# A change to a kernel

A Trainium2 kernel in raw Bass. Each change is traced through the code before it is run; then its result is given, and at the end why.

## The inputs

From the reference program:

~~~python
D_MODEL = 1024
BATCH = 1
SEQ = 256
DEPTH = 1
PLE_DIM = 256
SGU_CHUNK = 128
SGU_GROUPS = 8
SGU_WIDTH = D_MODEL
SGU_GROUP_DIM = SGU_WIDTH // SGU_GROUPS
ATT_HEADS = 16
HEAD_DIM = 64
ATT_WIDTH = ATT_HEADS * HEAD_DIM
MOBA_BLOCK = 256
MOBA_TOPK = 3
Q_CHUNK = 64
REL_BUCKETS = 32
REL_MAX_DIST = 1024
D_FF = 4 * D_MODEL
EPS = 1e-6
SPLITS = (SGU_WIDTH, SGU_WIDTH, ATT_WIDTH, ATT_WIDTH, ATT_WIDTH, D_MODEL, D_MODEL)
IN_COLS = sum(SPLITS)
_gather_blocks = jax.vmap(jax.vmap(lambda blocks, idx: blocks[idx]))
SSD_HEAD_DIM = 64
D_SSD = D_MODEL
SSD_HEADS = D_SSD // SSD_HEAD_DIM
SSD_GROUPS = 2
SSD_STATE = 128
CONV_K = 4
SSD_CHUNK = 128
CONV_CH = D_SSD + 2 * SSD_GROUPS * SSD_STATE
ATTN_HEAD_DIM = 64
D_ATTN = D_MODEL
ATTN_Q_HEADS = D_ATTN // ATTN_HEAD_DIM
ATTN_KV_HEADS = 2
Q_PER_KV = ATTN_Q_HEADS // ATTN_KV_HEADS
D_KV = ATTN_KV_HEADS * ATTN_HEAD_DIM
WINDOW = 128
ATTN_SCALE = ATTN_HEAD_DIM ** -0.5
D_MIX = D_SSD + D_ATTN
MOE_GROUPS = 8
TOP_K = 2
def setup_inputs(seed=0):
    out = dict(first_inputs(seed))
    for name, value in second_inputs(seed + 1).items():
        if name != "x":
            out[name + "_2"] = value
    return out
def setup_inputs(seed=0):
    import zlib
    import numpy as np
    out = dict(_drawn_inputs(seed))
    spreads = {}
    factors = {'ln_v_g': 3.988,
     'ln_v_b': 6.666,
     'norm_ple_g': 5.083,
     'conv_b_2': 2.727,
     'd_skip_2': 6.491,
     'ssd_norm_2': 3.778,
     'attn_sinks_2': 5.111,
     'attn_norm_2': 2.793,
     'norm_ffn_2': 4.178,
     'norm_final_2': 2.818}
    for name, (base, spread) in spreads.items():
        noise = np.random.default_rng([zlib.crc32(name.encode()), seed]).standard_normal(out[name].shape)
        drawn = base * np.exp(spread * noise) if base else spread * noise
        out[name] = __import__('jax').numpy.asarray(drawn.astype(out[name].dtype))
    for name, factor in factors.items():
        out[name] = (out[name] * factor).astype(out[name].dtype)
    return out
~~~

## The kernel

This version passes the check below. Parts that the changes do not touch are left out, as marked.

~~~python
from contextlib import ExitStack
import math
import numpy as np
import concourse.bass as bass
from concourse import mybir
F32 = mybir.dt.float32
F32R = mybir.dt.float32r
I32 = mybir.dt.int32
ALU = mybir.AluOpType
ACT = mybir.ActivationFunctionType
AX_X = mybir.AxisListType.X
P = 128
D = 1024
S = 256
MT = S // P
# ... lines 16 to 36 left out
PANELS = ([("v", 0), ("v", 1), ("u", 0), ("u", 1), ("q", 0), ("q", 1), ("k", 0), ("k", 1),
# ... lines 38 to 40 left out
          + [("xbc", 0), ("q2", 0), ("q2", 1), ("kv2", 0), ("xbc", 1), ("xbc", 2), ("z", 0), ("z", 1)]
          + [("wo2", 2), ("wo2", 3), ("wo2", 0), ("wo2", 1)])
NP = len(PANELS)
AT = {panel: p for p, panel in enumerate(PANELS)}
EMPTIED_BY = {"v": "aa", "u": "aa", "q": "ad", "k": "ad", "va": "ad", "gb": "aa", "ga": "aa", "wo": "dd",
              "ff1": "aa", "ff2": "", "pp": "", "pg": "aa", "q2": "ad", "kv2": "da", "xbc": "ad",
# ... lines 47 to 60 left out
def program(nc, x_in, p_in, norm_mix_g, w_in, w_sgu, b_sgu, ln_v_g, ln_v_b, rel_bias, w_out, norm_ffn_g,
# ... lines 62 to 67 left out
    def panel_source(kind, j):
# ... lines 69 to 80 left out
        at = {"z": 0, "xbc": D, "q2": 2576, "kv2": 3600}[kind]
        return columns(w_in_2, at + 512 * j, 256 if kind == "kv2" else 512)
    with ExitStack() as ctx:
# ... lines 84 to 121 left out
        stats = sb("stats", [P, 16])
# ... lines 123 to 135 left out
        def rows_area(n):
            return area(n).rearrange("p (m c) -> p m c", m=MT)
        def cols_area(n, tiles=KT):
            return area(n, tiles * S // 2048).rearrange("p (k t) -> p k t", k=tiles)
        xn = rows_area(9)
        v_rows, uT, qT, kT, va, sgaT, sgbT = (rows_area(0), cols_area(1), cols_area(2), cols_area(3),
                                             rows_area(4), cols_area(5), cols_area(6))
# ... lines 143 to 149 left out
        ln_vecs = rows_area(4)
        hid = area(9)
        final_g = area(8)[:, 0:D]
        xg = rows_area(7)
        p_rows = area(8)[:, 1024:1536].rearrange("p (m c) -> p m c", m=MT)
        pT_hi, pT_lo = hid_hi[:, 0:2, :], hid_lo[:, 0:2, :]
        p_proj = rows_area(9)
        gate_rows = rows_area(5)
        q2T, xraw, xc, sz = (cols_area(0), area(1, 2)[:, 0:CT * (S + TAPS - 1)].rearrange("p (c t) -> p c t", c=CT),
                             area(3, 2)[:, 0:CT * S].rearrange("p (c t) -> p c t", c=CT), rows_area(5))
        scale_row = area(6)[:, 0:S]
        xtok, xdt, y, att = rows_area(6), rows_area(7), rows_area(8), rows_area(9)
# ... lines 162 to 170 left out
        t_all = rows_area(1)
        gains = rows_area(5)
# ... lines 173 to 205 left out
        xn_a, xn_d, turned, hT_a, hT_d = sem("xn_by_scalar"), sem("xn_by_vector"), sem("turned"), sem("hT_by_scalar"), sem("hT_by_vector")
# ... lines 207 to 212 left out
        merged, x_ready, hid_squared, hid_rounded, hid_ready = (sem("merged"), sem("x_ready"), sem("hid_squared"),
# ... lines 214 to 247 left out
            def link(ins):
                count[0] += 1
                ins.then_inc(step, 1)
                eng.wait_ge(step, count[0])
# ... lines 252 to 275 left out
        T_MIX, T_MERGED, T_FFN, T_PLE, T_MIX2, T_ATT, T_SSD, T_FFN2 = range(8)
# ... lines 277 to 279 left out
        BESIDE_2 = (("xbc", 1), ("xbc", 2), ("z", 0), ("z", 1))
        FIRST, SECOND = pair_of(AT["z", 0]), pair_of(AT["z", 1])
        X_MLP, X_PLE, X_OUT1, X_MIX2, X_MOE = 4, 8, 10, 14, 18
# ... lines 283 to 402 left out
        def _(pool):
# ... lines 404 to 431 left out
            for half in range(2):
                at = slice(512 * half, 512 * half + 512)
                pool.wait_ge(x_ready, X_MLP + 2 * half + 2)
# ... lines 435 to 440 left out
            for m in range(MT):
                nc.gpsimd.tensor_scalar(x[:, m, :], xg[:, m, :], stats[:, 8 + m:9 + m], 1.0, ALU.mult, ALU.mult).then_inc(x_ready, 1)
            nc.gpsimd.memset(xraw[:, :, 0:TAPS - 1], 0.0).then_inc(pads_zero, 1)
            pool.wait_ge(row_ready, 1)
            for j in range(3):
                pool.wait_ge(emptied_a, emptied("a", AT["xbc", j]))
# ... lines 447 to 457 left out
            for half in range(2):
                pool.wait_ge(x_ready, X_OUT1 + 2 * half + 2)
# ... lines 460 to 465 left out
        def _(act):
# ... lines 467 to 487 left out
            def turn(t, places=range(4)):
                _, gain = TURNS[t]
                for b in places:
                    act.wait_ge(turned, turns_before(t) + b + 1)
                    for k in (2 * b, 2 * b + 1):
                        psum = turn_bank(t, b)[:, S * (k % 2):S * (k % 2) + S]
                        last = act_((hT if t == T_FFN2 else h_hi)[:, k, :], psum, ACT.Copy, scale=col(gain, k) if gain else 1.0)
                    last.then_inc(hT_a, 1)
            def split(*halves):
                for q in halves:
                    act.wait_ge(landed[q % RAW], 16 * (q // RAW + 1))
                    if q >= 4:
                        act.wait_ge(panel_done, q // 2 - 1)
                    for source, hi, _ in pieces(q):
                        last = act_(hi, source, ACT.Copy)
                    last.then_inc(w_rounded, 1)
            def split_panel(p):
                split(2 * p, 2 * p + 1)
            def empty(kind, j):
                p = AT[kind, j]
                act.wait_ge(panel_done, p + 1)
                for b, engine in enumerate(EMPTIED_BY[kind]):
# ... lines 510 to 539 left out
                    elif kind == "xbc":
# ... lines 541 to 566 left out
            def round_merged(n, first, last_one, groups):
                act.wait_ge(merged, n)
                act_(merged_hi[:, first:last_one, :], sgbT[:, first:last_one, :], ACT.Copy, scale=0.5).then_inc(hT_a, groups)
# ... lines 570 to 600 left out
            split_panel(1)
            for kind, j in (("v", 0), ("v", 1), ("u", 0)):
                empty(kind, j)
                split_panel(AT[kind, j] + 2)
            act.wait_ge(v_mean, 1)
            act_(stats[:, 14:16], stats[:, 14:16], ACT.Sqrt).then_inc(v_root, 1)
            for kind, j in (("u", 1), ("q", 0), ("q", 1), ("k", 0), ("k", 1), ("va", 0), ("va", 1)):
                empty(kind, j)
                if (kind, j) != ("va", 1):
                    split_panel(AT[kind, j] + 2)
            for j in range(KT):
                if j:
                    pair_turned(j - 1)
                if j % 2:
                    empty(*(("gb", 0), ("ga", 0), ("gb", 1), ("ga", 1))[j // 2])
                head_exp(2 * j)
                head_exp(2 * j + 1)
                for q in SPLIT_BESIDE[j]:
                    split(2 * AT["ga", 0] + q)
                if j == 4:
                    round_merged(1, 0, 4, 2)
                if j == 7:
                    round_merged(2, 4, 6, 1)
            pair_turned(KT - 1)
            split(2 * AT["wo", 1] + 1)
            round_merged(3, 6, 8, 1)
            split(2 * AT["ff1", 0])
            turn(T_FFN, (0, 1))
            split(2 * AT["ff1", 0] + 1)
            turn(T_FFN, (2, 3))
            split(2 * AT["ff1", 1])
            load_roots()
            act.wait_ge(emptied_d, emptied("d", AT["wo", 1]))
            sum_squares(x, D, xn)
            split(2 * AT["ff1", 1] + 1)
            norm(None, MT)
            act.wait_ge(rstd_ready, norms[0])
            for j in range(8):
                empty("ff1", j)
                split_panel(AT["ff1", j] + 2)
                hidden(j)
            for j in (2, 3, 4):
                split_panel(AT["ff2", j])
            act.wait_ge(p_turned, 1)
            act_(pT_hi.rearrange("p k t -> p (k t)"), banks[0][:, :], ACT.Copy).then_inc(pT_rounded, 1)
            for p in (AT["ff2", 5], AT["pp", 0], AT["ff2", 6]):
                split_panel(p)
            act.wait_ge(panel_done, AT["pp", 0] + 1)
            for half in range(2):
                for m in range(MT):
                    act_(p_proj[:, m, 512 * half:512 * half + 512], banks[2 * half + m][:, :], ACT.Copy).then_inc(p_kept, 1)
            split_panel(AT["ff2", 7])
            split(2 * AT["pg", 0])
            turn(T_PLE, (0, 1))
            split(2 * AT["pg", 0] + 1)
            turn(T_PLE, (2, 3))
            split(2 * AT["pg", 1])
            norm_x(x_ready, X_MLP, rows_area(3))
            split(2 * AT["pg", 1] + 1)
            act.wait_ge(dtw_loaded, 16)
# ... lines 661 to 669 stand in the diff
            load_roots()
            act.wait_ge(x_ready, X_PLE)
            sum_squares(x, D, rows_area(3))
            act.wait_ge(xg_ready, 2)
            sum_squares(xg, D, rows_area(2), 2)
            split(2 * AT["q2", 0] + 1)
            norms[0] += 2
            act.wait_ge(mean_ready, norms[0])
            act_(stats[:, 4:8], stats[:, 4:8], ACT.Sqrt).then_inc(root_ready, 2)
            act.wait_ge(rstd_ready, norms[0])
            for kind, j in (("xbc", 0), ("q2", 0)):
                empty(kind, j)
                split_panel(AT[kind, j] + 2)
            act.wait_ge(dt_in, 1)
            act_(dts[:, 2], dts[:, 1], ACT.Exp, scale=-1.0).then_inc(dt_exp, 1)
            act.wait_ge(heads_loaded, 64)
            act_(heads4[:, 1, :], heads4[:, 1, :], ACT.Exp).then_inc(w_exp, 1)
            act.wait_ge(dt_in, 2)
            act_(dts[:, 4], dts[:, 3], ACT.Ln).then_inc(dt_log, 1)
            empty("q2", 1)
            split_panel(AT["xbc", 1])
            empty("kv2", 0)
            for step in range(HEADS):
                head_exp(HEADS + step)
                if step >= 1:
                    head_turned(HEADS + step - 1)
                if step >= 2:
                    head_scaled(HEADS + step - 2)
                if step == 3:
                    act.wait_ge(sums_ready, 1)
                    act_(dts[:, 8], dts[:, 6], ACT.Exp)
                    act_(dts[:, 9, 0], dts[:, 7, 0], ACT.Exp).then_inc(end_exp, 1)
                if step % 4 == 3 and step < HEADS - 1:
                    empty(*BESIDE_2[step // 4])
                if step in SPLIT_AT:
                    split(2 * AT["xbc", 2] + SPLIT_AT.index(step))
            def conv_silu(j):
                act.wait_ge(conv_ready, 4 * j + 4)
                part = xc[:, 4 * j:4 * j + 4, :].rearrange("p c t -> p (c t)")
                act_(part, part, ACT.Silu).then_inc(xc_ready, 1)
            conv_silu(2)
            head_turned(2 * HEADS - 1)
            head_scaled(2 * HEADS - 2)
            turn(T_ATT, (0, 1))
            conv_silu(0)
            head_scaled(2 * HEADS - 1)
            conv_silu(1)
            empty("z", 1)
            for b in (1, 3):
                act.wait_ge(x_turned, b + 1)
                act_(xtok[:, b // 2, 512:1024], x_turn_bank(b)[:, :], ACT.Copy).then_inc(xtok_a, 1)
            act.wait_ge(emptied_a, emptied("a", AT["z", 1]))
            act_(sz[:, :, 0:512], sz[:, :, 0:512], ACT.Silu).then_inc(z_ready, 1)
            turn(T_ATT, (2, 3))
            def segments(n):
                m, q = n // 4, n % 4
                act.wait_ge(seg_made, n + 1)
                if m:
                    act.wait_ge(diag_made, m)
                for h in range(4):
                    last = act_(decay[:, 4 * q + h, :], banks[FIRST + n % 2][:, P * h:P * h + P], ACT.Relu,
                                bias=dts[:, 6, m, 4 * q + h:4 * q + h + 1], scale=-1.0)
                last.then_inc(seg_ready_a, 1)
            def decay_exps(*places):
                for n in places:
                    act.wait_ge(seg_ready_a if n % 2 else seg_ready_d, n // 2 + 1)
                    part = decay[:, 4 * (n % 4):4 * (n % 4) + 4, :].rearrange("p h l -> p (h l)")
                    act_(part, part, ACT.Exp, scale=-1.0 if n % 2 else 1.0).then_inc(decay_exp, 1)
            segments(1)
            decay_exps(0, 1)
            split(2 * AT["wo2", 3])
            segments(3)
            decay_exps(2, 3)
            split(2 * AT["wo2", 3] + 1)
            act.wait_ge(heads_kept, 2 * HEADS)
            act_(rows_area(0)[:, 0, :], att[:, 0, :], ACT.Square, accum_out=stats[:, 0:1]).then_inc(squares, 1)
            split(2 * AT["wo2", 0])
            act.wait_ge(state_made, 1)
            for g in range(SSD_G):
                last = act_(state[:, 512 * g:512 * g + 512], banks[FIRST + g][:, :], ACT.Copy)
            last.then_inc(state_ready, 1)
            segments(5)
            decay_exps(4, 5)
            segments(7)
            decay_exps(6, 7)
            load_roots()
            norms[0] += 1
            act.wait_ge(mean_ready, norms[0])
            act_(stats[:, 4:6], stats[:, 4:6], ACT.Sqrt).then_inc(root_ready, 1)
            act.wait_ge(rstd_ready, norms[0])
            for m, g in ((0, 0), (0, 1), (1, 0)):
                act.wait_ge(y_gated, m + 1)
                part = slice(512 * g, 512 * g + 512)
                last = act_(xtok[:, m, part], y[:, m, part], ACT.Square, accum_out=stats[:, 2 * m + g:2 * m + g + 1])
            last.then_inc(squares, 1)
            turn(T_SSD, (0, 1))
            split(2 * AT["wo2", 0] + 1)
            turn(T_SSD, (2, 3))
            split(2 * AT["wo2", 1])
            norm(T_SSD, 4)
            split(2 * AT["wo2", 1] + 1)
# ... lines 771 to 777 stand in the diff
            last.then_inc(squares, 1)
            norm(T_FFN2, MT)
            act.wait_ge(rstd_ready, norms[0])
            for m in range(MT):
                last = act_(diagonals[:, m, :], ident[:, :], ACT.Copy, scale=stats[:, 8 + m:9 + m])
            last.then_inc(t_rounded, 1)
            for m in range(MT):
                act.wait_ge(t_made, 3 + m)
                act_(t_hi[:, m, :], t_all[:, m, :], ACT.Copy, scale=stats[:, 8 + m:9 + m]).then_inc(t_rounded, 1)
            for n in range(2 * MT):
                act.wait_ge(left_made, n + 1)
                act_(t_lo[:, n // 2, 512 * (n % 2):512 * (n % 2) + 512], banks[LEFT[n]][:, :], ACT.Copy).then_inc(t_ready, 1)
            act.wait_ge(route_max, 1)
            act_(step_exp, steps, ACT.Exp)
            act_(group_exp, from_top, ACT.Exp).then_inc(route_exp, 1)
            def gather(couple, half, bank=0):
                act.wait_ge(gathered, 4 * couple + 2 * half + 1)
                act_(xeT[:, 4 * half:4 * half + 2].rearrange("p k o s -> p (k o s)"), banks[bank][:, :], ACT.Copy).then_inc(xe_a, 1)
            def experts(couple, odd, first=False, last=False):
                i = 2 * couple + odd
                closing = odd and last
                act.wait_ge(gated, 2 * i + 2)
                act_(h_e[:, :], banks[2][:, :], ACT.Silu).then_inc(silu_ready, 1)
                if odd and not last:
                    gather(couple + 1, 0)
                act.wait_ge(he_turned, i + 1)
                act_(heT[:, :, :].rearrange("p c s -> p (c s)"), banks[2][:, :], ACT.Copy).then_inc(heT_ready, 1)
                act.wait_ge(put_turned, i + 1)
                if not first:
                    act.wait_ge(ye_d, i)
                act_(gates_seen[:, :], banks[3][:, 0:S], ACT.Copy, accum_out=gate_of_slot).then_inc(gate_kept, 1)
                if odd and not last:
                    gather(couple + 1, 1)
                act.wait_ge(gate_kept, i + 1)
                for half in range(2):
                    if closing and half == 0:
                        act.wait_ge(half_downed, couple + 1)
                    else:
                        act.wait_ge(downed, 2 * i + 2)
                    act_(y_hi[:, 512 * half:512 * half + 512], banks[half][:, :], ACT.Copy, scale=gate_of_slot).then_inc(ye_a, 1)
            gather(0, 0)
            gather(0, 1, 2)
            experts(0, 0, first=True)
            experts(0, 1)
            act.wait_ge(marks_done, 1)
            fullest = act.value_load(count_i[0:1, NE:NE + 1], min_val=0, max_val=S)
            with act.Fori(1, PAIRS // 2 - 1) as j:
                experts(j, 0)
                experts(j, 1)
            experts(PAIRS // 2 - 1, 0)
            experts(PAIRS // 2 - 1, 1, last=True)
            with act.If(fullest > SLOTS):
                with act.Fori(1, PASSES) as r:
                    gather(r * (PAIRS // 2), 0)
                    gather(r * (PAIRS // 2), 1, 2)
                    with act.Fori(0, PAIRS // 2 - 1) as j:
                        experts(r * (PAIRS // 2) + j, 0)
                        experts(r * (PAIRS // 2) + j, 1)
                    experts(r * (PAIRS // 2) + (PAIRS // 2 - 1), 0)
# ... lines 837 to 846 left out
        def _(pe):
# ... lines 848 to 860 left out
            def hT_ready(t, k=KT - 1):
                pe.wait_ge(hT_d, 4 * t + k // 2 + 1)
# ... lines 863 to 869 left out
            def quarter(kind, j, c, fresh=None):
# ... lines 871 to 876 left out
                if kind in ("u", "q", "k", "ga", "gb", "q2", "ff1", "xbc"):
# ... lines 878 to 1013 left out
            for j in range(8):
# ... lines 1015 to 1033 left out
                for k in range(KT):
                    if k % 4 == 0:
                        pe.wait_ge(w_ready, 2 * p + k // 4 + 1)
                    if j == 7 and k == 4:
                        pe.wait_ge(p_kept, 4)
                        pe.wait_ge(x_ready, 2)
# ... lines 1040 to 1047 left out
            pe.wait_ge(x_ready, X_MLP)
# ... lines 1049 to 1056 left out
            pe.wait_ge(x_ready, X_MLP + 2)
# ... lines 1058 to 1060 left out
            part("xbc", 0, 0, (0, 1))
            pe.wait_ge(x_ready, X_PLE)
            turn(T_MIX2, (2, 3))
            part("xbc", 0, 0, (2, 3))
            hT_ready(T_MIX2)
            part("xbc", 0, 1, range(4))
# ... lines 1067 to 1170 left out
                    last = mm(banks[SECOND + n // 8][:, DH * (n % 8):DH * (n % 8) + DH], decay[:, n, :],
                              xdt[:, m, DH * n:DH * n + DH], start=True, stop=True)
                last.then_inc(diag_made, 1)
            def segments(*places):
                for n in places:
                    m, q = n // 4, n % 4
                    if n >= 2:
                        pe.wait_ge(seg_ready_a if n % 2 else seg_ready_d, n // 2)
                    for i in range(4):
                        last = mm(banks[FIRST + n % 2][:, P * i:P * i + P], a[:, m, 4 * q + i:4 * q + i + 1].to_broadcast([P, P]),
                                  upper[:, :], start=True, stop=True)
                    last.then_inc(seg_made, 1)
            segments(0, 1)
            project_out(2, True, True, (2,), fresh=T_ATT)
            segments(2)
            project_out(2, True, True, (3,), fresh=T_ATT)
            segments(3)
            pe.wait_ge(b_ready, 1)
            project_out(3, True, True, (0,))
            diagonal(0)
            pe.wait_ge(xde_ready, 1)
            pe.wait_ge(seg_ready_a, 2)
            pe.wait_ge(seg_ready_d, 2)
            for g in range(SSD_G):
                last = mm(banks[FIRST + g][:, :], b_tok[:, g, :], xde[:, 512 * g:512 * g + 512], start=True, stop=True)
            last.then_inc(state_made, 1)
            project_out(3, True, True, (1,))
            pe.wait_ge(state_ready, 1)
            segments(4, 5)
            pe.wait_ge(diag_taken, 2)
            for g in range(SSD_G):
                last = mm(banks[SECOND + g][:, :], xc[:, 10 + g, P:S], state[:, 512 * g:512 * g + 512], start=True, stop=True)
            last.then_inc(off_made, 1)
            segments(6, 7)
            project_out(3, True, True, (2,))
            diagonal(1)
            project_out(3, True, True, (3,))
            def project_state(j, group, fresh=None):
                p = AT["wo2", j]
                pe.wait_ge(w_ready, 2 * p + group + 1)
                for k in range(4 * group, 4 * group + 4):
                    if fresh is not None and k % 2 == 0:
                        hT_ready(fresh, k)
                    for m in range(MT):
                        ins = product(banks[4 + 2 * m + group][:, :], h, (every, k, slice(P * m, P * m + P)),
                                      parts(p), (every, k, every), k % 4 == 0, k % 4 == 3)
                ins.then_inc(half_projected, 1)
            pe.wait_ge(y_gated, 2)
            turn(T_SSD, (0, 1))
            pe.wait_ge(y_gated, 3)
            turn(T_SSD, (2, 3))
            pe.wait_ge(att_added, 2)
            project_state(0, 0, T_SSD)
            pe.wait_ge(att_added, 4)
            project_state(0, 1, T_SSD)
            pe.wait_ge(half_added, 2)
            project_state(1, 0)
            pe.wait_ge(x_ready, X_OUT1 + 2)
            turn(T_FFN2, (0, 1))
# ... lines 1230 to 1239 stand in the diff
            pe.wait_ge(x_ready, X_MIX2)
            turn(T_FFN2, (2, 3))
            route(1).then_inc(routed, 1)
            def keep_rows(*places):
                for b in places:
                    last = mm(banks[4 + b][:, :], ident[:, :], x[:, b // 2, 512 * (b % 2):512 * (b % 2) + 512], start=True, stop=False)
                return last
            keep_rows(0, 1)
            pe.wait_ge(flags_made, 3)
            pe.wait_ge(t_rounded, 1)
            for m in range(MT):
                pe.wait_ge(t_made, 3 + m)
                for half in range(2):
                    part, bank = slice(512 * half, 512 * half + 512), banks[LEFT[2 * m + half]]
                    if (m, half) == (0, 1):
                        pe.wait_ge(logits_kept, 1)
                    if (m, half) == (1, 1):
                        pe.wait_ge(t_ready, 1)
                    mm(bank[:, :], diagonals[:, m, :], t_all[:, m, part], start=True, stop=False)
                    if half == 0:
                        pe.wait_ge(t_rounded, m + 2)
                    mm(bank[:, :], minus_ident[:, :], t_hi[:, m, part], start=False, stop=True).then_inc(left_made, 1)
            pe.wait_ge(marks_ready, 1)
            ranks = banks[3]
            mm(ranks[:, 0:NE], above_b, marks[:, 0, :], start=True, stop=True)
            mm(ranks[:, NE:2 * NE], ones_b, marks[:, 0, :], start=True, stop=False)
            mm(ranks[:, NE:2 * NE], above_b, marks[:, 1, :], start=False, stop=True)
            mm(ranks[:, 2 * NE:3 * NE], ones_b, marks[:, 0, :], start=True, stop=False)
            mm(ranks[:, 2 * NE:3 * NE], ones_b, marks[:, 1, :], start=False, stop=True).then_inc(ranks_made, 1)
            def gather(couple, half, first_bank=0):
                for b in range(2):
                    for k in range(4 * half + 2 * b, 4 * half + 2 * b + 2):
                        for m in range(MT):
                            for t in (t_hi, t_lo):
                                last = mm(banks[first_bank + b][:, S * (k % 2):S * (k % 2) + S], t[:, m, P * k:P * k + P],
                                          pick_r[:, m, :, :].rearrange("p e s -> p (e s)"),
                                          start=(m == 0 and t is t_hi), stop=(m == 1 and t is t_lo))
                    last.then_inc(gathered, 1)
            reopened = [False]
            def scatter_half(half, m, closing=False):
                for y in (y_hi, y_lo):
                    last = mm(banks[4 + 2 * m + half][:, :], put[:, m, :], y[:, 512 * half:512 * half + 512],
                              start=False, stop=closing and y is y_lo, skip_group_check=reopened[0])
                return last
            def scatter():
                for m in range(MT):
                    for half in range(2):
                        last = scatter_half(half, m)
                last.then_inc(scattered, 1)
            def last_scatter(final):
                pe.wait_ge(put_ready, 2 * final + 2)
                pe.wait_ge(ye_a, 4 * final + 3)
                pe.wait_ge(half_rounded, final + 1)
                for m in range(MT):
                    last = scatter_half(0, m, True)
                last.then_inc(half_scattered, 1)
                pe.wait_ge(ye_a, 4 * final + 4)
                pe.wait_ge(ye_d, 2 * final + 2)
# ... lines 1298 to 1398 left out
        def _(dve):
# ... lines 1400 to 1419 left out
            def turn(t, places=range(4)):
                _, gain = TURNS[t]
                for b in places:
                    if t == T_FFN2:
                        dve.wait_ge(turned, turns_before(t) + b + 1)
                    else:
                        dve.wait_ge(hT_a, 4 * t + b + 1)
                    for k in (2 * b, 2 * b + 1):
                        psum = turn_bank(t, b)[:, S * (k % 2):S * (k % 2) + S]
                        if t == T_FFN2:
# ... lines 1430 to 1434 left out
                    last.then_inc(hT_d, 1)
            def split(*halves):
                for q in halves:
                    dve.wait_ge(w_rounded, q + 1)
                    for source, hi, lo in pieces(q):
                        last = tt(lo, source, hi, ALU.subtract)
                    last.then_inc(w_ready, 1)
            def split_panel(p):
                split(2 * p, 2 * p + 1)
            def hidden(j, next_split):
# ... lines 1445 to 1448 left out
                split_panel(next_split)
# ... lines 1450 to 1455 left out
            def empty(kind, j):
                p = AT[kind, j]
                dve.wait_ge(panel_done, p + 1)
                for b, engine in enumerate(EMPTIED_BY[kind]):
# ... lines 1460 to 1473 left out
                    elif kind == "xbc":
# ... lines 1475 to 1517 left out
            def split_merged(first, last_one, groups):
                dve.wait_ge(hT_a, 4 * T_MERGED + last_one // 2)
                tiles = slice(first, last_one)
                flat = lambda v: v[:, tiles, :].rearrange("p k t -> p (k t)")
                stt(flat(merged_lo), flat(sgbT), 0.5, flat(merged_hi), ALU.mult, ALU.subtract).then_inc(hT_d, groups)
# ... lines 1523 to 1536 left out
            for b in range(4):
                dve.wait_ge(hT_a, 4 * T_MIX + b + 1)
# ... lines 1539 to 1543 left out
            split_panel(1)
# ... lines 1545 to 1549 left out
            split_panel(AT["u", 0])
            dve.wait_ge(emptied_a, emptied("a", AT["v", 1]))
            for m in range(MT):
# ... lines 1553 to 1558 left out
                if m == 0:
                    split_panel(AT["u", 1])
            ts(stats[:, 14:16], stats[:, 14:16], 1.0 / D, EPS, ALU.mult, ALU.add).then_inc(v_mean, 1)
            split_panel(AT["q", 0])
# ... lines 1563 to 1569 left out
            split_panel(AT["q", 1])
            for j in range(2):
                empty("q", j)
                split_panel(AT["q", j] + 2)
# ... lines 1574 to 1581 left out
            for kind in ("k", "va"):
                for j in range(2):
                    empty(kind, j)
                    if (kind, j) != ("va", 1):
                        split_panel(AT[kind, j] + 2)
# ... lines 1587 to 1596 left out
                if j == 3:
                    gate_mixed(0)
                if j == 4:
                    merge(0, 4)
                if j == 5:
                    split_merged(0, 4, 2)
                if j == 7:
                    merge(4, 6)
                    split_merged(4, 6, 1)
                split(*(2 * AT["ga", 0] + q for q in SPLIT_BESIDE[j]))
            gate_pair(KT - 1)
            merge(6, 8)
            split_merged(6, 8, 1)
            split(2 * AT["wo", 1] + 1)
            empty("wo", 0)
            split(2 * AT["ff1", 0])
            turn(T_FFN, (0, 1))
            empty("wo", 1)
            split(2 * AT["ff1", 0] + 1)
            turn(T_FFN, (2, 3))
            split(2 * AT["ff1", 1])
            dve.wait_ge(emptied_d, emptied("d", AT["wo", 1]))
            sum_squares(x, D, xn)
            rstd(MT, D, between=(2 * AT["ff1", 1] + 1,))
            link(tt(ffn_scale[:, :], stats[:, 8:10], stats[:, 8:10], ALU.mult))
            for j in range(8):
                hidden(j, AT["ff1", j] + 2)
            for j in (2, 3, 4):
                split_panel(AT["ff2", j])
            dve.wait_ge(pT_rounded, 1)
            tt(pT_lo.rearrange("p k t -> p (k t)"), banks[0][:, :], pT_hi.rearrange("p k t -> p (k t)"), ALU.subtract)\
                .then_inc(pT_ready, 1)
            for p in (AT["ff2", 5], AT["pp", 0], AT["ff2", 6], AT["ff2", 7]):
                split_panel(p)
            def add_mlp(half):
                dve.wait_ge(panel_done, AT["ff2", 6 + half] + 1)
                for m in range(MT):
                    part = x[:, m, 512 * half:512 * half + 512]
                    stt(part, banks[4 + 2 * m + half][:, :], ffn_scale[:, m:m + 1], part, ALU.mult, ALU.add).then_inc(x_ready, 1)
            add_mlp(0)
            split(2 * AT["pg", 0])
            turn(T_PLE, (0, 1))
            split(2 * AT["pg", 0] + 1)
            add_mlp(1)
            turn(T_PLE, (2, 3))
            split(2 * AT["pg", 1])
            dve.wait_ge(x_ready, X_MLP)
            sum_squares(x, D, rows_area(3))
            rstd(MT, D)
            split(2 * AT["pg", 1] + 1)
            dve.wait_ge(dtw_rounded, 1)
            tt(dtw_lo[:, :, :], dtw[:, :, :], dtw_hi[:, :, :], ALU.subtract).then_inc(dtw_ready, 1)
            def add_ple(half):
                at = slice(512 * half, 512 * half + 512)
                if half == 0:
                    dve.wait_ge(p_kept, 4)
                for m in range(MT):
                    dve.wait_ge(emptied_a, emptied("a", AT["pg", half]) - 1 + m)
# ... lines 1655 to 1663 stand in the diff
            dve.wait_ge(x_ready, X_PLE)
            sum_squares(x, D, rows_area(3))
            dve.wait_ge(xg_ready, 2)
            sum_squares(xg, D, rows_area(2), 3)
            r1, r2 = stats[:, 8:10], stats[:, 10:12]
            norms[0] += 2
            dve.wait_ge(squares, norms[0])
            link(ts(stats[:, 4:6], stats[:, 0:2], 1.0 / D, EPS, ALU.mult, ALU.add))
            link(recip(stats[:, 12:14], stats[:, 4:6]))
            link(tt(stats[:, 6:8], stats[:, 2:4], stats[:, 12:14], ALU.mult))
            ts(stats[:, 6:8], stats[:, 6:8], 1.0 / D, EPS, ALU.mult, ALU.add).then_inc(mean_ready, 2)
            dve.wait_ge(root_ready, norms[0])
            link(recip(stats[:, 8:12], stats[:, 4:8]))
            tt(mix_scale[:, :], r2, r1, ALU.mult).then_inc(rstd_ready, 2)
            dve.wait_ge(rstd_ready, norms[0])
            link(ts(neg_mix[:, :], mix_scale[:, :], -1.0, None, ALU.mult))
            split(2 * AT["q2", 0] + 1)
            dve.wait_ge(row_made, 1)
            copy(scale_row, banks[5][:, 0:S]).then_inc(row_ready, 1)
            dve.wait_ge(row_ready, 1)
            dve.wait_ge(dt_made, 1)
            tt(dt_cols, banks[4][0:HEADS, 0:S], scale_row[0:HEADS, :], ALU.mult).then_inc(dt_kept, 1)
            def conv(c):
                j = c // 4
                dve.wait_ge(xbc_scaled, j + 1)
                dve.wait_ge(emptied_d, emptied("d", AT["xbc", j]))
                if c == 0:
                    dve.wait_ge(pads_zero, 1)
                last = ts(xc[:, c, :], xraw[:, c, 3:3 + S], col("conv_w", 3 * CT + c), col("conv_b", c), ALU.mult, ALU.add)
                for tap in range(TAPS - 1):
                    link(last)
                    last = stt(xc[:, c, :], xraw[:, c, tap:tap + S], col("conv_w", tap * CT + c), xc[:, c, :],
                               ALU.mult, ALU.add)
                last.then_inc(conv_ready, 1)
            for kind, j in (("xbc", 0), ("q2", 0)):
                empty(kind, j)
                split_panel(AT[kind, j] + 2)
            dve.wait_ge(heads_loaded, 64)
            dve.wait_ge(dt_turned, 1)
            link(tt(dts[:, 0], banks[4][:, S:S + 32].rearrange("p (m h) -> p m h", m=MT),
                    heads4[:, 0:1, :].to_broadcast([P, MT, HEADS]), ALU.add))
            stt(dts[:, 1], dts[:, 0], -1.0, dts[:, 0], ALU.mult, ALU.max).then_inc(dt_in, 1)
            ts(neg_sink[:, :], heads4[:, 3, :], -1.0, None, ALU.mult).then_inc(sink_ready, 1)
            dve.wait_ge(sink_ready, 1)
            dve.wait_ge(dt_exp, 1)
            ts(dts[:, 3], dts[:, 2], 1.0, None, ALU.add).then_inc(dt_in, 1)
            dve.wait_ge(dt_in, 2)
            link(ts(dts[:, 10], dts[:, 3], 1.0, None, ALU.subtract))
            link(ts(dts[:, 11], dts[:, 10], 0.0, None, ALU.is_equal))
            dve.wait_ge(dt_log, 1)
            tt(dts[:, 12], dts[:, 4], dts[:, 11], ALU.add)
            link(tt(dts[:, 10], dts[:, 10], dts[:, 11], ALU.add))
            link(recip(dts[:, 13], dts[:, 10]))
            link(tt(dts[:, 12], dts[:, 12], dts[:, 13], ALU.mult))
            link(tt(dts[:, 12], dts[:, 12], dts[:, 2], ALU.mult))
            link(ts(dts[:, 13], dts[:, 0], 0.0, None, ALU.max))
            link(tt(dts[:, 0], dts[:, 12], dts[:, 13], ALU.add))
            dve.wait_ge(w_exp, 1)
# ... lines 1722 to 1725 left out
            split_panel(AT["xbc", 1])
# ... lines 1727 to 1729 left out
            for step in range(HEADS + 2):
# ... lines 1731 to 1739 left out
                if step in (3, 7):
                    empty("xbc", 1 + step // 4)
                if step - 1 in SPLIT_AT:
                    split(2 * AT["xbc", 2] + SPLIT_AT.index(step - 1))
# ... lines 1744 to 1792 left out
            def add_state(j, group):
# ... lines 1794 to 1796 left out
                for m in range(MT):
                    part = x[:, m, 512 * j:512 * j + 512]
                    stt(part, banks[4 + 2 * m + group][:, :], stats[:, 8 + 2 * m + group:9 + 2 * m + group], part, ALU.mult, ALU.add)\
                        .then_inc(x_ready if group else half_added, 1)
            def add_att(half):
                dve.wait_ge(x_ready, X_OUT1)
# ... lines 1803 to 1805 left out
                    stt(part, banks[4 + 2 * m + half][:, :], att_scale[:, m:m + 1], part, ALU.mult, ALU.add).then_inc(att_added, 1)
            segments(0)
            decays(0)
            segments(2)
            decays(1)
            split(2 * AT["wo2", 3])
            decays(2)
            decays(3)
            skip(0)
            split(2 * AT["wo2", 3] + 1)
            add_diagonal(0, 0)
            add_diagonal(0, 1)
            split(2 * AT["wo2", 0])
            skip(1)
            dve.wait_ge(heads_kept, 2 * HEADS)
            sum_squares(att, D, rows_area(0))
            norms[0] += 1
            dve.wait_ge(squares, norms[0])
            ts(stats[:, 4:6], stats[:, 0:2], 1.0 / D, EPS, ALU.mult, ALU.add).then_inc(mean_ready, 1)
            segments(4)
            decays(4)
            dve.wait_ge(off_made, 1)
            for half in range(2):
                hs = slice(8 * half, 8 * half + 8)
                last = tt(xde[:, 512 * half:512 * half + 512].rearrange("p (h d) -> p h d", h=8),
                          banks[SECOND + half][:, :].rearrange("p (h d) -> p h d", h=8),
                          dts[:, 8, 1, hs].unsqueeze(2).to_broadcast([P, 8, DH]), ALU.mult)
            last.then_inc(off_taken, 1)
            segments(6)
            decays(5)
            dve.wait_ge(off_taken, 1)
            link(tt(y[:, 1, :], y[:, 1, :], xde, ALU.add))
            decays(6)
            decays(7)
            dve.wait_ge(root_ready, norms[0])
            recip(att_scale[:, :], stats[:, 4:6]).then_inc(rstd_ready, 1)
            dve.wait_ge(rstd_ready, norms[0])
            gate(0, 0, 1)
            add_att(0)
            for half in range(2):
                add_diagonal(1, half)
                gate(1, half)
            turn(T_SSD, (0, 1))
            dve.wait_ge(y_gated, 3)
            part = y[:, 1, 512:]
            link(nc.vector.tensor_tensor_reduce(xtok[:, 1, 512:], part, part, 1.0, 0.0, ALU.mult, ALU.add, stats[:, 3:4]))
            norms[0] += 1
            dve.wait_ge(squares, norms[0])
            ts(stats[:, 4:8], stats[:, 0:4], 2.0 / D, EPS, ALU.mult, ALU.add).then_inc(mean_ready, 1)
            add_att(1)
            split(2 * AT["wo2", 0] + 1)
            turn(T_SSD, (2, 3))
            split(2 * AT["wo2", 1])
            dve.wait_ge(root_ready, norms[0])
            recip(stats[:, 8:12], stats[:, 4:8]).then_inc(rstd_ready, 1)
            dve.wait_ge(rstd_ready, norms[0])
            add_state(0, 0)
            split(2 * AT["wo2", 1] + 1)
            add_state(0, 1)
# ... lines 1865 to 1870 stand in the diff
            dve.wait_ge(routed, 1)
            for m in range(MT):
                last = ts(logits[:, m, :], banks[m][:, 0:72], stats[:, 8 + m:9 + m], None, ALU.mult)
            last.then_inc(logits_kept, 1)
            dve.wait_ge(logits_kept, 1)
            experts_only = slice(1, 9)
            scores = logits.rearrange("p m (g e) -> p m g e", e=EG)
            rows = lambda v: v.rearrange("p m g e -> p (m g) e")
            row = lambda v: v.rearrange("p m g -> p (m g)")
            every = [P, MT * 9, EG]
            order = iota[:, 0:EG].unsqueeze(1).to_broadcast(every)
            def first_of(values, top, under, first, one):
                link(nc.vector.tensor_reduce(row(top), rows(values), AX_X, ALU.max))
                link(tt(rows(under), rows(values), row(top).unsqueeze(2).to_broadcast(every), ALU.is_lt))
                link(stt(rows(under), rows(under), 1000.0, order, ALU.mult, ALU.add))
                link(nc.vector.tensor_reduce(row(first), rows(under), AX_X, ALU.min))
                link(tt(rows(one), order, row(first).unsqueeze(2).to_broadcast(every), ALU.is_equal))
            first_of(scores, tops, below, firsts, chosen)
            group_one, best, second = chosen[:, :, 0, :], chosen[:, :, experts_only, :], chosen2[:, :, experts_only, :]
            link(stt(rows(rest), rows(chosen), -3e38, rows(scores), ALU.mult, ALU.add))
            first_of(rest, tops2, below2, firsts2, chosen2)
            in_group = group_one.unsqueeze(3).to_broadcast([P, MT, EG, EG])
            both = rest[:, :, experts_only, :]
            link(tt(rows(rest), rows(chosen), rows(chosen2), ALU.add))
            tt(marks.rearrange("p m (g e) -> p m g e", g=EG), both, in_group, ALU.mult).then_inc(marks_ready, 1)
            tt(steps, tops2[:, :, experts_only], tops[:, :, experts_only], ALU.subtract)
            tt(from_top, scores[:, :, 0, :], tops[:, :, 0:1].to_broadcast([P, MT, EG]), ALU.subtract).then_inc(route_max, 1)
            place = one_hot[:, 4]
            dve.wait_ge(marks_ready, 1)
            dve.wait_ge(ranks_made, 1)
            ranks = banks[3]
            link(stt(place, ranks[:, 0:2 * NE].rearrange("p (m e) -> p m e", m=MT), 1.0, marks, ALU.add, ALU.mult))
            def finish_routing():
                link(nc.vector.tensor_reduce(gate_sum[:, 0, :], ranks[:, 2 * NE:3 * NE], AX_X, ALU.max))
                copy(count_i[:, 0:NE], ranks[:, 2 * NE:3 * NE])
                copy(count_i[:, NE:NE + 1], gate_sum[:, 0, :]).then_inc(marks_done, 1)
            def finish_gates():
                dve.wait_ge(marks_done, 1)
                dve.wait_ge(route_exp, 1)
                link(nc.vector.tensor_reduce(gate_sum[:, :, 0], group_exp, AX_X, ALU.add))
                link(recip(gate_one, gate_sum))
                link(ts(gate_two, step_exp, 1.0, None, ALU.add))
                link(recip(gate_two, gate_two))
                link(tt(gate_two, gate_two, gate_one.to_broadcast([P, MT, EG]), ALU.mult))
                link(tt(step_exp, step_exp, gate_two, ALU.mult))
                by = lambda v: v.unsqueeze(3).to_broadcast([P, MT, EG, EG])
                of_best, of_second = below[:, :, experts_only, :], below2[:, :, experts_only, :]
                link(tt(of_best, best, by(gate_two), ALU.mult))
                link(tt(of_second, second, by(step_exp), ALU.mult))
                link(tt(rows(below), rows(below), rows(below2), ALU.add))
                link(tt(one_hot[:, 3].rearrange("p m (g e) -> p m g e", g=EG), of_best, in_group, ALU.mult))
            slots4 = iota[:, :].unsqueeze(1).unsqueeze(1).to_broadcast([P, MT, 4, SLOTS])
            def choose(couple, at_pair, first=False):
                if not first:
                    dve.wait_ge(gathered, 4 * couple)
                    dve.wait_ge(picked_g, couple)
                at = bass.ds(at_pair * 4, 4)
                tt(pick_r[:, :, :, :], slots4, place[:, :, at].unsqueeze(3).to_broadcast([P, MT, 4, SLOTS]), ALU.is_equal).then_inc(picked, 1)
            def choose_gates(couple, at_pair):
# ... lines 1930 to 2023 left out
~~~

## The check

Each version is built for the chip and then run in the instruction-level simulator with its race detector on. The run must end, and the outputs must be finite and agree with the reference within bounds. A version can fail by a data race, a semaphore race, a deadlock, NaN or inf, wrong values, a read of memory that it has not written, or a refusal by the build. The simulator fills memory that was never written with NaN and refuses most reads of bytes that still belong to an earlier tile. The race detector takes semaphore waits and drains, with what follows from them, as order. Queue order serves between TensorE's matmuls and transposes, except in the row-tile case below; on another engine it does not order a compute instruction's write after an earlier compute instruction's read, whatever the distance. It also counts as data races, when nothing orders them, two engines on one PSUM bank and 32-partition quadrant, reads included; two matmuls from different row tiles of one tiling mode into one bank and quadrant; and two Pool instructions in which different Q7 cores both read or both write the same 16 partitions, the cores being counted from each operand's start partition. A wait on an engine's compute instruction covers its earlier compute instructions. Most reads of SBUF or PSUM bytes last written under another tensor's name are refused, padding included.

## Change 1, to the kernel above

~~~diff
--- before.py
+++ after.py
@@ -661,9 +661,8 @@
             act_(dtw_hi[:, :, :], dtw[:, :, :], ACT.Copy).then_inc(dtw_rounded, 1)
             act.wait_ge(mix_gain, 1)
             empty("pg", 0)
-            split(2 * AT["xbc", 0])
+            split_panel(AT["xbc", 0])
             turn(T_MIX2, (0, 1))
-            split(2 * AT["xbc", 0] + 1)
             empty("pg", 1)
             turn(T_MIX2, (2, 3))
             split(2 * AT["q2", 0])
@@ -771,7 +770,7 @@
             load_roots()
             for half in range(2):
                 turn(T_FFN2, (2 * half + 1,))
-                for m in range(MT):
+                for m in range(MT - half):
                     part = slice(512 * half, 512 * half + 512)
                     last = act_(rows_area(2)[:, m, part], x[:, m, part], ACT.Square,
                                 accum_out=stats[:, 2 * half + m:2 * half + m + 1])
@@ -1230,10 +1229,12 @@
             project_state(1, 1)
             pe.wait_ge(router_loaded, 32)
             def route(half):
-                pe.wait_ge(hT_d, 4 * T_FFN2 + half + 1)
-                pe.wait_ge(hT_a, 4 * T_FFN2 + half + 1)
-                for m in range(MT):
-                    for k in range(4 * half, 4 * half + 4):
+                for k in range(4 * half, 4 * half + 4):
+                    if k % 4 == 0:
+                        pe.wait_ge(hT_d, 4 * T_FFN2 + half + 1)
+                    if k == (0 if half == 0 else 6):
+                        pe.wait_ge(hT_a, 4 * T_FFN2 + half + 1)
+                    for m in range(MT):
                         last = mm(banks[m][:, 0:72], hT[:, k, P * m:P * m + P], routerw[:, k, :], start=(k == 0), stop=(k == KT - 1))
                 return last
             route(0)
@@ -1655,9 +1656,8 @@
                     link(tt(gate_rows[:, m, at], gate_rows[:, m, at], p_proj[:, m, at], ALU.mult))
                     tt(x[:, m, at], x[:, m, at], gate_rows[:, m, at], ALU.add).then_inc(x_ready, 1)
             add_ple(0)
-            split(2 * AT["xbc", 0])
+            split_panel(AT["xbc", 0])
             turn(T_MIX2, (0, 1))
-            split(2 * AT["xbc", 0] + 1)
             add_ple(1)
             turn(T_MIX2, (2, 3))
             split(2 * AT["q2", 0])
@@ -1865,6 +1865,9 @@
             turn(T_FFN2, (0,))
             add_state(1, 0)
             add_state(1, 1)
+            dve.wait_ge(x_ready, X_MIX2)
+            part = x[:, 1, 512:]
+            link(nc.vector.tensor_tensor_reduce(rows_area(2)[:, 1, 512:], part, part, 1.0, 0.0, ALU.mult, ALU.add, stats[:, 3:4]))
             turn(T_FFN2, (2,))
             rstd(MT, D, in_halves=True)
             dve.wait_ge(consts_made, 1)
~~~

### Trace

**Step 1. Hunks in diff order.**
- Scalar queue, near 661: `split_panel(AT["xbc", 0])` replaces two half splits, so the second half moves ahead of `turn(T_MIX2, (0, 1))`. Touches raw slots, hi weights, `landed`, `panel_done`, `w_rounded`.
- Scalar queue, near 771: `range(MT - half)` drops the square for half 1, m 1. Touches `rows_area(2)`, `stats` column 3, `squares`.
- Tensor queue, `route`: k becomes the outer loop, m the inner, and the `hT_a` wait in half 1 moves to k = 6. Touches banks 0 and 1, `hT`, `routerw`.
- Vector queue, near 1655: the same move as on the scalar side. Touches lo weights, `w_rounded`, `w_ready`.
- Vector queue, near 1865: adds a wait on `x_ready`, a `tensor_tensor_reduce` into `rows_area(2)[:, 1, 512:]` and `stats[:, 3:4]`, and a link.

**Step 2. Scalar split moved earlier.** Let p = `AT["xbc", 0]`. For q = 2p and q = 2p+1 the waits are `landed[q % RAW]` and `panel_done >= q // 2 - 1`, which is p-1 for both. Does the second half now overwrite hi weights in use? The threshold p-1 means panels 0 to p-2 are finished, and it is the same number for both halves. The first half already ran at this place under that guard, so the second half meets an equal one. The wait moves with the instruction because it lives inside `split`.

**Step 3. Could the move close a cycle?** The scalar queue now needs the landing of 2p+1 before it evacuates T_MIX2 places 0 and 1. The vector queue runs `add_ple(0)`, both halves of p, then `turn(T_MIX2, (0, 1))`. Its split waits `w_rounded >= 2p+1` and `2p+2`, both raised by the scalar queue before the scalar turn. The scalar turn waits on `turned`, for which the tensor queue first waits `x_ready >= X_MLP + 2` = 6. That is met by two increments of `add_ple(0)`, and these precede the splits. `add_ple(0)` needs the scalar `empty("pg", 0)`, also before the split. The loads are issued in lines left out; nothing printed ties the load of 2p+1 to the T_MIX2 turn. `w_rounded` and `w_ready` rise in the same q order as before, so no threshold changes meaning. No cycle appears.

**Step 4. Pending readers of the T_MIX2 data.** `part("xbc", 0, 1, range(4))` on the tensor queue gains only an earlier `w_ready`. The turn's own order comes from `turned` and `hT_a`, which the move leaves alone. Nothing is opened here.

**Step 5. Which columns does each engine now fill?** Scalar loop, half 0: m 0 and 1 give `stats` columns 0 and 1. Half 1: `MT - half` = 1, so m 0 alone, column 2. The vector instruction fills column 3, with `part = x[:, 1, 512:]`, which is m 1 of half 1. All four sums exist. The `squares` increment sits on the half 1, m 0 square. `rstd(MT, D, in_halves=True)` follows on the vector queue; its body is left out. Its read of column 3 comes after `link`, which increments `step` on the reduce and waits for it. The Trainium skill's vector-engine page says that the drain after an operation does not make a same-engine read-after-write safe, so that link is what matters, and it is there.

**Step 6. Is x complete when the vector engine reads it?** `X_OUT1` = 10. `add_state(0, 1)` raises `x_ready` to 12 and `add_state(1, 1)` to 14, m 0 then m 1, by `x_ready if group else half_added`. The new `dve.wait_ge(x_ready, X_MIX2)` asks for 14, so both final adds are complete. These increments are earlier on the same queue, so the wait cannot block, and only they can bring the count from 10 to 14.

**Step 7. Is column 3 free to overwrite?** Its printed earlier reader is `ts(stats[:, 4:8], stats[:, 0:4], ...)`, which increments `mean_ready`. The scalar engine's `norm` waits for the mean and gives the root; the vector queue then waits `root_ready`, followed by `rstd_ready`. That chain orders the new write after the read. `add_state` reads columns 8 to 11, which are other bytes.

**Step 8. Does the discarded product collide in area 2?** `rows_area(2)[:, 1, 512:]` is columns 1536 to 2047. The scalar squares write 0 to 511 and 1024 to 1535 for half 0, and 512 to 1023 for half 1. They are disjoint. `xraw` takes `CT * (S + TAPS - 1)`; the conv indexes c up to 11 and `3:3 + S`, so 12 × 259 = 3108 columns, ending at column 1059 of area 2. Some names at lines 143 to 149 and 162 to 170 are left out, so a tenant such as `decay` cannot be placed. If it lay there, its last reader `diagonal(1)` raises `diag_made`, and the vector queue consumes that product in `add_diagonal(1, half)` well before. The old scalar square wrote the same bytes a little later, so live contents were not kept there. A later tenant that waits on `squares` alone would be unordered with the new write, but no printed line shows one.

**Step 9. Operand legality.** The form equals the printed reduce into `xtok[:, 1, 512:]`: fp32, 512 columns, SBUF, accumulator in `stats[:, 3:4]`. Both inputs are the same slice from partition 0, so they start in one quadrant.

**Step 10. `route` by hand.** T_FFN2 = 7, base 28. Vector turns places 0 and 2, giving `hT_d` 29 and 30; scalar turns 1 and 3, giving `hT_a` 29 and 30. Half 0: at k = 0 both waits ask 29, covering k 0 to 3. Half 1: k = 4 waits `hT_d >= 30`, place 2, k 4 and 5; k = 6 waits `hT_a >= 30`, place 3, k 6 and 7. Each tile is awaited before use.

**Step 11. Interleaved accumulation.** The order is k0m0, k0m1, ..., k7m1, with m 0 in bank 0 and m 1 in bank 1. The Trainium skill's PSUM page says that a starting matmul clears written-bits only in its own bank and quadrants, so `start` at k 0 in bank 1 spares bank 0. `stop` is at k = 7, and `last` is k7m1, whose increment of `routed` follows k7m0 since matmuls complete in program order.

**Step 12. A bank conflict from the later `hT_a` wait?** At k 4 and 5 banks 0 and 1 are written while the scalar engine may still read the place 3 turn bank. `turn_bank` is left out. However, that turn is issued after `route(0)` has opened sums in banks 0 and 1 that `route(1)` continues with `start=False`; a turn into either bank would have spoiled them. So places 2 and 3 lie elsewhere. In half 0 both waits still precede the first matmul.

**Step 13. Weighing.** No fault was found. The riskiest new access is the vector reduce on x half 1 with its output in area 2 and column 3; `dve.wait_ge(x_ready, X_MIX2)` closes its input and the `link` its result. The remaining doubt is left-out tenants of area 2. The forecast is that the version passes.

Verdict before the run: it passes the check (chance of passing: 88 in 100).

### Result

The version passed the check.

## Why change 1 passed

A near version failed with a data race:

~~~text
PsumBankConflict: PSUM bank conflict (core 0): PE WRITE(bank1) and the earlier Activation READ(bank1) both use PSUM bank 1, partitions 0-31, and nothing orders them: the earlier instruction is Activation instruction #436 and engine PE is only synchronized with Activation instructions through #433.
Prior Instruction I-3644 : ACT Activation out=[dt.float32@hT_set+768:[[2048, 128], [1, 256]]] in=[dt.float32@bank1_set+256:[[512, 128], [1, 256]], 0, dt.float32@cols_set+111:[[124, 128], [1, 1]], 0] func=ActivationFunctionType.Copy  update:S[hT_by_scalar]++1
[cut]
~~~

From that version to this one:

~~~diff
--- before.py
+++ after.py
@@ -1233,5 +1233,5 @@
                     if k % 4 == 0:
                         pe.wait_ge(hT_d, 4 * T_FFN2 + half + 1)
-                    if k % 4 == 2:
+                    if k == (0 if half == 0 else 6):
                         pe.wait_ge(hT_a, 4 * T_FFN2 + half + 1)
                     for m in range(MT):
~~~

The fragile place is `route(0)`, now k-outer. Its second matmul, k = 0 with m = 1, already writes bank 1. In the near version nothing made it wait until the scalar engine had emptied place 1 of `turn(T_FFN2, (0, 1))` from that bank. The near message shows scalar reading bank 1 at offset 256 into `hT_set+768`, which is k = 3, place 1.

What keeps it right is `if k == (0 if half == 0 else 6):` before `pe.wait_ge(hT_a, 4 * T_FFN2 + half + 1)`. In half 0 the tensor queue waits for 29 before any write. The near version's `k % 4 == 2` put that wait at k = 2, so k = 0 and 1 ran first. Place 1's data was not needed until k = 2, but its bank was. The part of the message shown gives no id for the writing matmul; it is likely k = 0, m = 1.

Half 1 waits at k = 6 in both versions. Places 2 and 3 are turned after `route(0)` has opened sums in banks 0 and 1, so they must use other banks. `hT_d` at k = 0 likewise covers vector's place 0.

The rule is in the message and the PSUM page: two engines on one bank and quadrant need an order, reads included. The original m-outer loop had both waits ahead of every matmul.

On a chip. No chip run of this version is shown, and a pass in the simulator leaves that open.

The trace in hindsight. The forecast was right. Step 12 decided it: it asked whether the later `hT_a` wait opens a bank conflict and closed half 0 with both waits preceding the first matmul, and half 1 by the sums left open in banks 0 and 1. It did not identify bank 1 as place 1's bank; the near message supplies that. Step 12 inferred the left-out `turn_bank`. Steps 3, 5, 7 and 8 leaned on left-out loads, `rstd`, `norm` and area tenants; the pass settles those doubts for the simulator. Step 13 ranked the new vector reduce as riskiest, whereas the near run places the tightest margin in `route`.

To carry over. When a wait for matmul operands is moved later into a loop, check whether it also protected the output banks from another engine's pending reads; place it before the first write to such a bank, not merely before the operand is needed.
